# A change to a kernel

A Trainium2 kernel in raw Bass. Each change is traced through the code before it is run; then its result is given, and at the end why.

## The inputs

From the reference program:

~~~python
D_MODEL = 1024
BATCH = 1
SEQ = 512
DEPTH = 1
MEM_LEN = 256
MLA_HEADS = 8
MLA_Q_RANK = 384
MLA_KV_RANK = 256
MLA_NOPE = 64
MLA_ROPE = 32
MLA_V = 64
Q_BLOCK = 128
RET_HEADS = 4
RET_DK = 128
RET_DV = 128
RET_CHUNK = 128
MIX_WIDTH = MLA_HEADS * MLA_V + RET_HEADS * RET_DV
IN_WIDTHS = (MLA_Q_RANK, MLA_KV_RANK, MLA_ROPE,
             RET_HEADS * RET_DK, RET_HEADS * RET_DK, RET_HEADS * RET_DV, RET_HEADS * RET_DV)
IN_WIDTH = sum(IN_WIDTHS)
IN_SPLITS = tuple(int(s) for s in np.cumsum(IN_WIDTHS)[:-1])
X_HEADS = 4
X_HEAD_DIM = D_MODEL // X_HEADS
PEER_KEYS = 128
PEER_EXPERTS = PEER_KEYS * PEER_KEYS
PEER_HEADS = 8
PEER_TOPK = 16
PEER_DKEY = 256
PEER_BLOCK = 128
ROPE_BASE = 10000.0
EPS = 1e-6
NEG = -1e30
kernel_name = "hymba_mla_retention_peer_block"
_drawn_inputs = setup_inputs
def setup_inputs(seed: int = 0) -> dict:
    key = jax.random.key(seed)
    ks = jax.random.split(key, 24)
    f32 = jnp.float32
    def nrm(k, shape, scale):
        return jax.random.normal(k, shape, f32) * scale
    def gain(k, shape):
        return 1.0 + 0.02 * jax.random.normal(k, shape, f32)
    L = DEPTH
    return {
        "x": nrm(ks[0], (BATCH, SEQ, D_MODEL), 1.0),
        "mem": nrm(ks[1], (BATCH, MEM_LEN, D_MODEL), 1.0),
        "g_mix": gain(ks[2], (L, D_MODEL)),
        "w_in": nrm(ks[3], (L, D_MODEL, IN_WIDTH), D_MODEL ** -0.5),
        "g_q_lora": gain(ks[4], (L, MLA_Q_RANK)),
        "w_uq": nrm(ks[5], (L, MLA_Q_RANK, MLA_HEADS * (MLA_NOPE + MLA_ROPE)), MLA_Q_RANK ** -0.5),
        "g_kv_lora": gain(ks[6], (L, MLA_KV_RANK)),
        "w_ukv": nrm(ks[7], (L, MLA_KV_RANK, MLA_HEADS * (MLA_NOPE + MLA_V)), MLA_KV_RANK ** -0.5),
        "g_ret_gn": gain(ks[8], (L, RET_HEADS * RET_DV)),
        "w_o": nrm(ks[9], (L, MIX_WIDTH, D_MODEL), MIX_WIDTH ** -0.5),
        "g_xattn": gain(ks[10], (L, D_MODEL)),
        "g_mem": gain(ks[11], (L, D_MODEL)),
        "w_xq": nrm(ks[12], (L, D_MODEL, D_MODEL), D_MODEL ** -0.5),
        "w_xkv": nrm(ks[13], (L, D_MODEL, 2 * D_MODEL), D_MODEL ** -0.5),
        "w_xo": nrm(ks[14], (L, D_MODEL, D_MODEL), D_MODEL ** -0.5),
        "g_ffn": gain(ks[15], (L, D_MODEL)),
        "w_pq": nrm(ks[16], (L, D_MODEL, PEER_HEADS * PEER_DKEY), D_MODEL ** -0.5),
        "sub_keys": nrm(ks[17], (L, 2, PEER_KEYS, PEER_DKEY // 2), (PEER_DKEY // 2) ** -0.5),
        "u_experts": nrm(ks[18], (L, PEER_EXPERTS, D_MODEL), D_MODEL ** -0.5),
        "v_experts": nrm(ks[19], (L, PEER_EXPERTS, D_MODEL), PEER_HEADS ** -0.5),
        "g_final": gain(ks[20], (D_MODEL,)),
    }
def setup_inputs(seed=0):
    import zlib
    import numpy as np
    out = dict(_drawn_inputs(seed))
    spreads = {}
    factors = {'g_q_lora': 6.967,
     'g_kv_lora': 5.881,
     'g_ret_gn': 3.401,
     'g_xattn': 6.751,
     'g_mem': 5.644,
     'g_final': 8.702,
     'g_ffn': 8.0}
    for name, (base, spread) in spreads.items():
        noise = np.random.default_rng([zlib.crc32(name.encode()), seed]).standard_normal(out[name].shape)
        drawn = base * np.exp(spread * noise) if base else spread * noise
        out[name] = __import__('jax').numpy.asarray(drawn.astype(out[name].dtype))
    for name, factor in factors.items():
        out[name] = (out[name] * factor).astype(out[name].dtype)
    return out
~~~

## The kernel

This version passes the check below. Parts that the changes do not touch are left out, as marked.

~~~python
from contextlib import ExitStack
import numpy as np
import concourse.bass as bass
from concourse import mybir
P = 128
ALU = mybir.AluOpType
ACT = mybir.ActivationFunctionType
AX = mybir.AxisListType
F32 = mybir.dt.float32
U32 = mybir.dt.uint32
SEQ, D = 512, 1024
NBLK = SEQ // P
GROUPS = ((0,), (1,), (2, 3))
GMAX = max(len(g) for g in GROUPS)
DC = D // P
H, NOPE, ROPE, VD = 8, 64, 32, 64
QK = NOPE + ROPE
QR, KVR = 384, 256
RH, RD = 4, 128
MEM = 256
MT = MEM // P
XH, XD = 4, 256
PH, KEYS, TOPK = 8, 128, 16
CW = 256
W_SLOTS = 4
ROWS = 8
BANKS = 6
HEAD_STEPS = 2 * TOPK + 1
LAG = 2
EPS = 1e-6
NEG = -1e30
LOW = -3.0e38
MLA_SCALE = QK ** -0.5
X_SCALE = XD ** -0.5
CONST = {}
# ... lines 36 to 41 left out
CONST_W = _at
# ... lines 43 to 54 left out
    scale = RD ** -0.5
# ... lines 56 to 82 left out
    for g, blocks in enumerate(GROUPS):
# ... lines 84 to 88 left out
def nth(item, b, items):
    blocks = next(g for g in GROUPS if b in g)
    return items * blocks[0] + item * len(blocks) + b - blocks[0] + 1
def hooks(g):
    return len(GROUPS[g]) * (H + RH + XH + PH) + 8
def share(g, i, total):
    n = hooks(g)
    return range(i * total // n, (i + 1) * total // n)
class Signal:
    def __init__(self, sem):
        self.sem, self.n = sem, 0
class Tile:
    def __init__(self, ap, full, free, use):
        self.ap, self.full, self.free = ap, (full, use), (free, use)
def build_trunk(nc, t, out, consts):
    chunks = chunk_list()
    chunk_no = {key: n for n, key in enumerate(chunks)}
    norms = norm_list()
    norm_no = {key: n for n, key in enumerate(norms)}
    with ExitStack() as ctx:
        def sb(name, shape, dt=F32):
            return ctx.enter_context(nc.sbuf_tensor(name, shape, dt))
        def sem(name):
            return ctx.enter_context(nc.semaphore(name))
        banks = [ctx.enter_context(nc.psum_tensor(f"bank{k}", [P, 512], F32)) for k in range(8)]
        cst = sb("cst", [P, CONST_W])
        h_sb = sb("h_sb", [P, NBLK, D])
# ... lines 116 to 123 left out
        rows = sb("rows", [P, ROWS, D])
# ... lines 125 to 133 left out
        mem_t = rows[:, 2 + MT:4 + MT, :].rearrange("p a (c n) -> p (a c) n", n=MEM)
        stage_u = sb("stage_u", [P, TOPK], U32)
        stage_v = sb("stage_v", [P, TOPK], U32)
        dots = sb("dots", [P, TOPK])
        acts = sb("acts", [P, TOPK])
        pick_w = sb("pick_w", [P, TOPK])
        ssq = sb("ssq", [P, len(norms)])
# ... lines 141 to 156 left out
        def cut(*shape):
            n = int(np.prod(shape))
            ap = scratch[:, at[0]:at[0] + n]
            at[0] += n
            assert at[0] <= 5216
            names = "abc"[:len(shape)]
            if len(shape) == 1:
                return ap
            return ap.rearrange(f"p ({' '.join(names)}) -> p {' '.join(names)}",
                                **dict(zip(names, shape)))
# ... lines 167 to 181 left out
        ret_sig = cut(RD)
        at[0] = 0
        xq_t = cut(2, 2, GMAX * P)
        rest = cut(KEYS)
        cand = cut(TOPK, TOPK)
        cand2 = cut(TOPK * TOPK)
        hit = cut(TOPK, TOPK)
        hit2 = cut(TOPK, TOPK)
        key_s = cut(2, TOPK)
        best = cut(TOPK)
        soft = cut(TOPK)
        picked = cut(2, TOPK)
        small = cut(8)
        key_i = sb("key_i", [P, 2, TOPK], U32)
        best_c = sb("best_c", [P, TOPK], U32)
        split = sb("split", [P, 2, TOPK], U32)
        def const(name):
            a, b = CONST[name]
            return cst[:, a:b]
        ident = const("ident")
# ... lines 202 to 210 left out
        row_in = [sem(f"row_in{s}") for s in range(ROWS)]
# ... lines 212 to 215 left out
        dve_step = Signal(sem("dve_step"))
# ... lines 217 to 237 left out
        best_ready = Signal(sem("best_ready"))
        soft_ready = Signal(sem("soft_ready"))
        expert_ready = Signal(sem("expert_ready"))
        stage_step = sem("stage_step")
        row_used = sem("row_used")
        row_claimed = sem("row_claimed")
        gelu_ready = sem("gelu_ready")
        weights_ready = sem("weights_ready")
        t_ready = Signal(sem("t_ready"))
        out_ready = Signal(sem("out_ready"))
        tiles = {}
        uses = [0] * 8
        turn = [0, 0]
        chunk_freed = {}
        def tile(*name):
            return tiles[name]
        block = ctx.enter_context(nc.Block())
        @block.tensor
        def _(pe):
            def open_tile(name, long_lived=False):
                if long_lived:
                    k = BANKS + turn[1] % (8 - BANKS)
                    turn[1] += 1
                else:
                    k = turn[0] % BANKS
                    turn[0] += 1
                if uses[k]:
                    pe.wait_ge(bank_free[k], uses[k])
                uses[k] += 1
                tiles[name] = Tile(banks[k], bank_full[k], bank_free[k], uses[k])
                return tiles[name]
            def turn_over(tl, src, n, rows_out=P):
                for i in range(n):
                    ins = pe.transpose(tl.ap[0:rows_out, i * P:(i + 1) * P], src(i), ident)
                ins.then_inc(tl.full[0], 1)
# ... lines 273 to 277 left out
            def release(g, kind, n, tl):
                chunk_freed[(g, kind, n)] = tl.full
            def left_operand(kind, blocks, done, value):
                for j, b in enumerate(blocks):
                    pe.wait_ge(done.sem, value(b))
                    for i in range(2):
                        tl = open_tile((kind, b, i))
                        turn_over(tl, lambda c: mix[:, j, (4 * i + c) * P:(4 * i + c + 1) * P], 4)
            def rows_product(g, kind, n, width, blocks, tag, src):
                w = weights(g, kind, n)
                for j, b in enumerate(blocks):
                    if n == 0:
                        pe.wait_ge(*tile(src, b, 1).free)
                    tl = open_tile((tag, n, b))
                    for c in range(DC):
                        ins = pe.matmul(tl.ap[:, 0:width], a_t[:, c, j * P:(j + 1) * P], w[:, c, 0:width],
                                        start=c == 0, stop=c == DC - 1)
                    ins.then_inc(tl.full[0], 1)
                release(g, kind, n, tl)
# ... lines 297 to 332 left out
            for g, blocks in enumerate(GROUPS):
# ... lines 334 to 400 left out
                                ins.then_inc(to.full[0], 1)
                        if g == 0 and h < 2 * XH:
                            memory_product(h)
                items = [(h, b) for h in range(RH) for b in blocks]
                for n in range(len(items) + 2):
                    if n < len(items):
                        h, b = items[n]
# ... lines 408 to 443 left out
                        tl = open_tile(("r_s", h, b))
                        pe.matmul(tl.ap[:, 0:P], ret_qk_t[:, k, RD:2 * RD], ret_qk_t[:, k, 0:RD],
                                  start=True, stop=True).then_inc(tl.full[0], 1)
                left_operand("out_t", blocks, mixed, lambda b: b + 1)
                for c in range(4):
                    rows_product(g, "o", c, CW, blocks, "wo", "out_t")
                left_operand("x_t", blocks, normed, lambda b: norm_no[("x", b)] + 1)
                items = [(h, b) for h in range(XH) for b in blocks]
                for n in range(len(items) + LAG):
                    if n < len(items):
# ... lines 454 to 473 left out
                            ins = pe.matmul(tl.ap[:, 0:XD], probs_t[:, i % 2, m * P:(m + 1) * P],
                                            xv[:, m, h * XD:(h + 1) * XD], start=m == 0, stop=m == MT - 1)
                        ins.then_inc(tl.full[0], 1)
                left_operand("xo_t", blocks, x_out, lambda b: nth(XH - 1, b, XH))
                for c in range(4):
                    rows_product(g, "xo", c, CW, blocks, "wxo", "xo_t")
                left_operand("f_t", blocks, normed, lambda b: norm_no[("ffn", b)] + 1)
                for h in range(PH + 1):
                    if h < PH:
                        columns_product(g, "pq", h, blocks, ("pq", g), "f_t")
# ... lines 484 to 490 left out
                                                xq_t[:, (h - 1) % 2, i, j * P:(j + 1) * P], sk[:, i, :],
                                                start=True, stop=True)
                            ins.then_inc(tl.full[0], 1)
        @block.sync
        def _(sp):
            def rows_of(gain):
                return gain.rearrange("(a n) -> a n", a=1)
            sp.dma_start(h_sb[:, 0, :], t["x"][0, 0:P, :]).then_inc(x_in[0], 16)
            sp.dma_start(cst[:, :], consts).then_inc(const_in, 16)
            def gain(dst, src):
                sp.dma_start(dst, src.partition_broadcast(P)).then_inc(gains_in, 16)
            gain(g_mix[:, :], t["g_mix"][0])
            def load_chunk(no):
                g, kind, n = chunks[no]
                slot = no % W_SLOTS
                if no >= W_SLOTS:
                    sp.wait_ge(*chunk_freed[chunks[no - W_SLOTS]])
                dst = w_ring[:, slot, :].rearrange("p (c n) -> p c n", c=DC)
                if kind == "uq":
                    w = t["w_uq"][0].rearrange("(c p) n -> p c n", p=P)
                    dst = w_ring[:, slot, 0:3 * 384].rearrange("p (c n) -> p c n", c=3)
                    parts = [(dst[:, 0:1, :], w[:, 0:1, n * 384:(n + 1) * 384]),
                             (dst[:, 1:3, :], w[:, 1:3, n * 384:(n + 1) * 384])]
                elif kind == "ukv":
                    w = t["w_ukv"][0].rearrange("(c p) n -> p c n", p=P)
                    dst = w_ring[:, slot, :].rearrange("p (c n) -> p c n", c=2)
                    parts = [(dst[:, i, :], w[:, i, :]) for i in range(2)]
                elif kind in ("qk", "vg"):
                    w = t["w_in"][0].rearrange("(c p) n -> p c n", p=P)
                    first = QR + KVR + ROPE + (0 if kind == "qk" else 2 * RH * RD) + n * RD
                    parts = [(dst[:, :, i * RD:(i + 1) * RD],
                              w[:, :, first + i * RH * RD:first + i * RH * RD + RD]) for i in range(2)]
                else:
                    name, first, width = {
                        "in": ("w_in", n * CW, min(CW, QR + KVR + ROPE - n * CW)),
                        "o": ("w_o", n * CW, CW), "xk": ("w_xkv", n * CW, CW),
                        "xv": ("w_xkv", D + n * CW, CW), "xq": ("w_xq", n * CW, CW),
                        "xo": ("w_xo", n * CW, CW), "pq": ("w_pq", n * CW, CW)}[kind]
                    w = t[name][0].rearrange("(c p) n -> p c n", p=P)
                    parts = [(dst[:, i:i + 4, 0:width], w[:, i:i + 4, first:first + width]) for i in (0, 4)]
                for d, s in parts:
                    sp.dma_start(d, s).then_inc(w_in_slot[slot], 16)
            for no in range(W_SLOTS):
                load_chunk(no)
            for m in range(MT):
                sp.dma_start(mem_rows[:, m, :], t["mem"][0, m * P:(m + 1) * P, :]).then_inc(mem_in, 16)
            sp.dma_start(t_cur[:, :], t["g_mem"][0].partition_broadcast(P)).then_inc(g_mem_in, 16)
            sp.dma_start(rows[:, 1, 0:2 * P].rearrange("k (p d) -> k p d", p=2),
                         t["sub_keys"][0].rearrange("p k d -> k p d")).then_inc(sub_in, 16)
            gain(g_q[:, :], t["g_q_lora"][0])
            gain(g_kv[:, :], t["g_kv_lora"][0])
            gain(g_ret[:, :], t["g_ret_gn"][0])
            gain(g_x[:, :], t["g_xattn"][0])
            gain(g_ffn[:, :], t["g_ffn"][0])
            for b in range(1, NBLK):
                sp.dma_start(h_sb[:, b, :], t["x"][0, b * P:(b + 1) * P, :]).then_inc(x_in[b], 16)
            for no in range(W_SLOTS, len(chunks)):
                load_chunk(no)
            sp.wait_ge(normed.sem, norm_no[("mix", NBLK - 1)] + 1)
            sp.dma_start(g_mix[:, :], t["g_final"].partition_broadcast(P)).then_inc(g_fin_in, 16)
            for b in range(NBLK):
                sp.wait_ge(out_ready.sem, b + 1)
                sp.dma_start(out[0, b * P:(b + 1) * P, :], rows[:, b, :]).then_inc(out_done, 16)
            sp.wait_ge(out_done, 16 * NBLK)
        @block.scalar
        def _(act):
            def link(ins, sig=act_step):
                ins.then_inc(sig.sem, 1)
                sig.n += 1
                act.wait_ge(sig.sem, sig.n)
            def empty(tl, dst, src):
                nc.scalar.activation(dst, src, ACT.Copy).then_inc(tl.free[0], 1)
                act.wait_ge(*tl.free)
            def square_root(kind, b, src, junk):
                n = norm_no[(kind, b)]
                link(nc.scalar.activation(junk, src, ACT.Square, accum_out=ssq[:, n:n + 1]))
                link(nc.scalar.activation(std[:, n:n + 1], ssq[:, n:n + 1], ACT.Sqrt, bias=eps, scale=1.0 / D),
                     std_ready)
            def left_operand(kind, blocks):
                for j, b in enumerate(blocks):
                    for i in range(2):
                        tl = tile(kind, b, i)
                        act.wait_ge(*tl.full)
                        empty(tl, a_t[:, 4 * i:4 * i + 4, j * P:(j + 1) * P],
                              tl.ap[:, :].rearrange("p (c n) -> p c n", c=4))
            def gelu(n):
                act.wait_ge(row_used, ROWS + n * 2 * TOPK + TOPK)
                nc.scalar.activation(acts[:, :], dots[:, :], ACT.Gelu).then_inc(gelu_ready, 1)
                act.wait_ge(gelu_ready, n + 1)
            place = [0]
            def hook(g):
                if g == 0:
                    return
                blocks_before = GROUPS[g - 1]
                steps = share(g, place[0] % hooks(g), len(blocks_before) * PH * HEAD_STEPS)
                place[0] = place[0] + 1 if place[0] + 1 < hooks(g) else 0
                for step in steps:
                    if step % HEAD_STEPS == TOPK:
                        gelu(blocks_before[0] * PH + step // HEAD_STEPS)
            act.wait_ge(const_in, 16)
            for g, blocks in enumerate(GROUPS):
                nb = len(blocks)
# ... lines 593 to 680 left out
                for n in range(len(items) + 1):
                    if n < len(items):
# ... lines 683 to 689 left out
                        if n >= 1:
                            act.wait_ge(ret_gated.sem, nth(*items[n - 1], RH))
                        link(nc.scalar.activation(ret_e, ret_in[:, k, 3 * RD:], ACT.Exp, scale=-1.0), ret_exp)
                        hook(g)
                    if n >= 1:
                        h, b = items[n - 1]
                        k = (n - 1) % 3
# ... lines 697 to 700 left out
                        tl = tile("r_t", h, b)
                        act.wait_ge(*tl.full)
                        empty(tl, ret_qk_t[:, k, :], tl.ap[:, 0:2 * RD])
                for j, b in enumerate(blocks):
                    act.wait_ge(gn_var.sem, b + 1)
                    link(nc.scalar.activation(gn_s[:, 1, :], gn_s[:, 0, :], ACT.Sqrt, bias=eps), gn_std)
                left_operand("out_t", blocks)
# ... lines 708 to 754 left out
                            link(nc.scalar.activation(soft, best, ACT.Exp, bias=small[:, 0:1],
                                                      accum_out=small[:, 1:2]), soft_ready)
                            hook(g)
            with act.Fori(GROUPS[-1][0] * PH, NBLK * PH) as n:
                gelu(n)
            for b in range(NBLK):
                act.wait_ge(weights_ready, NBLK * PH)
                act.wait_ge(row_used, ROWS + 2 * TOPK * PH * NBLK)
                square_root("fin", b, h_sb[:, b, :], mix[:, 0, :])
        @block.vector
        def _(dve):
            def link(ins, sig=dve_step):
                ins.then_inc(sig.sem, 1)
                sig.n += 1
                dve.wait_ge(sig.sem, sig.n)
            def last_read(ins, tl):
                ins.then_inc(tl.free[0], 1)
                dve.wait_ge(*tl.free)
            def spread(ap, *shape):
                return ap.to_broadcast([P, *shape])
            def norm(kind, b, src, dst, gain):
                n = norm_no[(kind, b)]
                dve.wait_ge(std_ready.sem, n + 1)
                link(nc.vector.reciprocal(rstd[:, n:n + 1], std[:, n:n + 1]))
                nc.vector.scalar_tensor_tensor(dst, src, rstd[:, n:n + 1], gain, ALU.mult, ALU.mult)\
                    .then_inc(normed.sem, 1)
                dve.wait_ge(normed.sem, n + 1)
            def rotate(x, dst, cos, sin, n, half, sig):
                a = rot_a[:, 0:n * 2 * half].rearrange("p (n t f) -> p n t f", n=n, t=2)
                b = rot_b[:, 0:n * 2 * half].rearrange("p (n t f) -> p n t f", n=n, t=2)
                c4 = cos.unsqueeze(1).unsqueeze(1).to_broadcast([P, n, 2, half])
                s4 = sin.unsqueeze(1).unsqueeze(1).to_broadcast([P, n, 2, half])
                link(nc.vector.tensor_tensor(a, x, c4, ALU.mult))
                link(nc.vector.tensor_tensor(b, x, s4, ALU.mult))
                link(nc.vector.tensor_tensor(dst[:, :, 0, :], a[:, :, 0, :], b[:, :, 1, :], ALU.subtract))
                link(nc.vector.tensor_tensor(dst[:, :, 1, :], b[:, :, 0, :], a[:, :, 1, :], ALU.add), sig)
# ... lines 791 to 798 left out
                        sig.n += 1
                    hook(g)
            def expert_step(n, b, step):
                per_head = 16 * (2 * TOPK // ROWS)
                if step < TOPK:
                    k = step
                    s = k % ROWS
                    dve.wait_ge(row_in[s], n * per_head + 16 * (k // ROWS + 1))
                    nc.vector.tensor_tensor_reduce(out=rows[:, s, :], in0=rows[:, s, :], in1=t_cur[:, :], scale=1.0,
                                                   scalar=0.0, op0=ALU.mult, op1=ALU.add,
                                                   accum_out=dots[:, k:k + 1]).then_inc(row_used, 1)
                elif step == TOPK:
                    dve.wait_ge(gelu_ready, n + 1)
                    g_n = gate[:, n, :] if isinstance(n, int) else gate[:, bass.ds(n, 1), :].rearrange("p a k -> p (a k)")
                    nc.vector.tensor_tensor(pick_w[:, :], acts[:, :], g_n, ALU.mult).then_inc(weights_ready, 1)
                    dve.wait_ge(weights_ready, n + 1)
                else:
                    k = step - TOPK - 1
                    s = k % ROWS
                    dve.wait_ge(row_in[s], n * per_head + 16 * ((TOPK + k) // ROWS + 1))
                    nc.vector.scalar_tensor_tensor(h_sb[:, b, :], rows[:, s, :], pick_w[:, k:k + 1], h_sb[:, b, :],
                                                   ALU.mult, ALU.add).then_inc(row_used, 1)
                    dve.wait_ge(row_used, ROWS + n * (2 * TOPK) + TOPK + k + 1)
            place = [0]
            def hook(g):
                if g == 0:
                    return
                first = GROUPS[g - 1][0]
                steps = share(g, place[0], len(GROUPS[g - 1]) * PH * HEAD_STEPS)
                place[0] = place[0] + 1 if place[0] + 1 < hooks(g) else 0
                for step in steps:
                    n = first * PH + step // HEAD_STEPS
                    if step % (PH * HEAD_STEPS) == 0:
                        expert_tokens(n // PH)
                    expert_step(n, n // PH, step % HEAD_STEPS)
            def expert_tokens(b):
                n = norm_no[("ffn", b)]
                link(nc.vector.scalar_tensor_tensor(t_cur[:, :], h_sb[:, b, :], rstd[:, n:n + 1], g_ffn[:, :],
                                                    ALU.mult, ALU.mult), t_ready)
            def choose(h, b):
                tl = tile("ps", h, b)
                dve.wait_ge(*tl.full)
                for p in range(2):
                    s = tl.ap[:, p * KEYS:(p + 1) * KEYS]
                    link(nc.vector.max(key_s[:, p, 0:8], s))
                    link(nc.vector.match_replace(rest, key_s[:, p, 0:8], s, LOW))
                    link(nc.vector.max(key_s[:, p, 8:16], rest))
                    link(nc.vector.max_index(key_i[:, p, 8:16], key_s[:, p, 8:16], rest))
                    ins = nc.vector.max_index(key_i[:, p, 0:8], key_s[:, p, 0:8], s)
                    if p == 0:
                        link(ins)
                    else:
                        last_read(ins, tl)
                link(nc.vector.tensor_tensor(cand, key_s[:, 0, :].unsqueeze(2).to_broadcast([P, TOPK, TOPK]),
                                             key_s[:, 1, :].unsqueeze(1).to_broadcast([P, TOPK, TOPK]), ALU.add))
                pairs = cand.rearrange("p a b -> p (a b)")
                link(nc.vector.max(best[:, 0:8], pairs))
                link(nc.vector.match_replace(cand2, best[:, 0:8], pairs, LOW))
                link(nc.vector.max(best[:, 8:16], cand2))
                link(nc.vector.tensor_scalar(small[:, 0:1], best[:, 0:1], -1.0, None, ALU.mult), best_ready)
                link(nc.vector.max_index(best_c[:, 0:8], best[:, 0:8], pairs))
                link(nc.vector.max_index(best_c[:, 8:16], best[:, 8:16], cand2))
                link(nc.vector.tensor_scalar(split[:, 0, :], best_c[:, :], 4, None, ALU.logical_shift_right))
                link(nc.vector.tensor_scalar(split[:, 1, :], best_c[:, :], 15, None, ALU.bitwise_and))
                for p in range(2):
                    link(nc.vector.tensor_tensor(hit, split[:, p, :].unsqueeze(2).to_broadcast([P, TOPK, TOPK]),
                                                 const("iota").unsqueeze(1).to_broadcast([P, TOPK, TOPK]),
                                                 ALU.is_equal))
                    link(nc.vector.tensor_tensor(hit2, hit, key_i[:, p, :].unsqueeze(1).to_broadcast([P, TOPK, TOPK]),
                                                 ALU.mult))
                    link(nc.vector.tensor_reduce(picked[:, p, :], hit2, AX.X, ALU.add))
                dve.wait_ge(soft_ready.sem, nth(h, b, PH))
                link(nc.vector.reciprocal(small[:, 2:3], small[:, 1:2]))
                link(nc.vector.tensor_scalar(gate[:, b * PH + h, :], soft, small[:, 2:3], None, ALU.mult))
                link(nc.vector.scalar_tensor_tensor(expert[:, b * PH + h, :], picked[:, 0, :], float(KEYS),
                                                    picked[:, 1, :], ALU.mult, ALU.add), expert_ready)
            dve.sem_inc(row_used, ROWS)
            dve.wait_ge(const_in, 16)
            for g, blocks in enumerate(GROUPS):
                nb = len(blocks)
# ... lines 879 to 1013 left out
                        choose(h, b)
                        hook(g)
            for b in GROUPS[-1]:
                expert_tokens(b)
                with dve.Fori(b * PH, (b + 1) * PH) as n:
                    for step in range(HEAD_STEPS):
                        expert_step(n, b, step)
            dve.wait_ge(g_fin_in, 16)
            for b in range(NBLK):
                norm("fin", b, h_sb[:, b, :], rows[:, b, :], g_mix[:, :])
                dve.sem_inc(out_ready.sem, 1)
        @block.gpsimd
        def _(pool):
            def gathers(n):
                for kind, (stage, table) in enumerate(((stage_u, t["u_experts"]), (stage_v, t["v_experts"]))):
                    nc.gpsimd.tensor_copy(stage[:, :], expert[:, bass.ds(n, 1), :].rearrange("p a k -> p (a k)"))\
                        .then_inc(stage_step, 1)
                    pool.wait_ge(stage_step, 2 * n + kind + 1)
                    for k in range(TOPK):
                        s = k % ROWS
                        pool.wait_ge(row_used, n * 2 * TOPK + kind * TOPK + k + 1)
                        pool.sem_inc(row_claimed, 1)
                        nc.gpsimd.indirect_dma_start(
                            rows[:, s, :], None, table[0],
                            bass.IndirectOffsetOnAxis(ap=stage[:, k:k + 1], axis=0)).then_inc(row_in[s], 16)
            for blocks in GROUPS:
                for j, b in enumerate(blocks):
                    with pool.Fori(b * PH, (b + 1) * PH) as n:
                        pool.wait_ge(expert_ready.sem, (n - b * PH) * len(blocks) + (blocks[0] * PH + j + 1))
                        gathers(n)
def r_count(h, b):
    n = 0
    for blocks in GROUPS:
# ... lines 1047 to 1053 left out
_INS = ["x", "mem", "g_mix", "w_in", "g_q_lora", "w_uq", "g_kv_lora", "w_ukv", "g_ret_gn", "w_o", "g_xattn", "g_mem",
        "w_xq", "w_xkv", "w_xo", "g_ffn", "w_pq", "sub_keys", "u_experts", "v_experts", "g_final"]
def kernel(**inputs):
# ... lines 1057 to 1060 left out
    for name in _INS:
        a = np.ascontiguousarray(inputs[name])
        arrays[f"in_{name}"] = a
        t[name] = nc.dram_tensor(f"in_{name}", a.shape, mybir.dt.from_np(a.dtype), kind="ExternalInput").ap()
    arrays["in_consts"] = constants()
    consts = nc.dram_tensor("in_consts", (P, CONST_W), F32, kind="ExternalInput").ap()
    out = nc.dram_tensor("out_0", (1, SEQ, D), F32, kind="ExternalOutput").ap()
# ... lines 1068 to 1071 left out
~~~

## The check

Each version is built for the chip and then run in the instruction-level simulator with its race detector on. The run must end, and the outputs must be finite and agree with the reference within bounds. A version can fail by a data race, a semaphore race, a deadlock, NaN or inf, wrong values, a read of memory that it has not written, or a refusal by the build. The simulator fills memory that was never written with NaN and refuses most reads of bytes that still belong to an earlier tile.

## Change 1, to the kernel above

~~~diff
--- before.py
+++ after.py
@@ -24,8 +24,14 @@
 CW = 256
 W_SLOTS = 4
 ROWS = 8
-BANKS = 6
+BANKS = 5
+SUM_BANK = 6
 HEAD_STEPS = 2 * TOPK + 1
+DVE_ROWS = TOPK + TOPK // 2
+PE_ROWS = TOPK // 2
+DIAGS = 4
+PER_HEAD = 16 * (2 * TOPK // ROWS)
+EARLY = 4
 LAG = 2
 EPS = 1e-6
 NEG = -1e30
@@ -89,11 +95,34 @@
 def nth(item, b, items):
     blocks = next(g for g in GROUPS if b in g)
     return items * blocks[0] + item * len(blocks) + b - blocks[0] + 1
-def hooks(g):
-    return len(GROUPS[g]) * (H + RH + XH + PH) + 8
-def share(g, i, total):
-    n = hooks(g)
-    return range(i * total // n, (i + 1) * total // n)
+SHARES = {"mla": 1.0, "ret": 2.0, "add": 1.3, "x": 2.0, "choose": 2.0}
+def step_plan():
+    plan = {}
+    places = []
+    for g, blocks in enumerate(GROUPS):
+        nb = len(blocks)
+        kinds = (["mla"] * (H * nb) + ["ret"] * (RH * nb) + ["add"] * 4 + ["x"] * (XH * nb) + ["add"] * 4
+                 + ["choose"] * (PH * nb))
+        places.append([(g, i, SHARES[k] * (nb if k == "add" else 1)) for i, k in enumerate(kinds)])
+        for i in range(len(kinds)):
+            plan[(g, i)] = range(0)
+    for g, blocks in enumerate(GROUPS):
+        chosen = PH * len(blocks)
+        where = places[g][-chosen + len(blocks):]
+        heads = PH * len(blocks)
+        if g + 1 < len(GROUPS):
+            where = where + places[g + 1][:-PH * len(GROUPS[g + 1])]
+        else:
+            heads = EARLY
+        total = heads * HEAD_STEPS
+        first = blocks[0] * PH * HEAD_STEPS
+        whole, seen, done = sum(w for *_, w in where), 0.0, 0
+        for gg, i, w in where:
+            seen += w
+            upto = round(total * seen / whole)
+            plan[(gg, i)] = range(first + done, first + upto)
+            done = upto
+    return plan
 class Signal:
     def __init__(self, sem):
         self.sem, self.n = sem, 0
@@ -105,6 +134,8 @@
     chunk_no = {key: n for n, key in enumerate(chunks)}
     norms = norm_list()
     norm_no = {key: n for n, key in enumerate(norms)}
+    plan = step_plan()
+    loop_from = GROUPS[-1][0] * PH + EARLY
     with ExitStack() as ctx:
         def sb(name, shape, dt=F32):
             return ctx.enter_context(nc.sbuf_tensor(name, shape, dt))
@@ -134,6 +165,7 @@
         mem_t = rows[:, 2 + MT:4 + MT, :].rearrange("p a (c n) -> p (a c) n", n=MEM)
         stage_u = sb("stage_u", [P, TOPK], U32)
         stage_v = sb("stage_v", [P, TOPK], U32)
+        diag = sb("diag", [P, DIAGS, P])
         dots = sb("dots", [P, TOPK])
         acts = sb("acts", [P, TOPK])
         pick_w = sb("pick_w", [P, TOPK])
@@ -182,11 +214,11 @@
         ret_sig = cut(RD)
         at[0] = 0
         xq_t = cut(2, 2, GMAX * P)
-        rest = cut(KEYS)
+        rest = cut(2, KEYS)
         cand = cut(TOPK, TOPK)
         cand2 = cut(TOPK * TOPK)
-        hit = cut(TOPK, TOPK)
-        hit2 = cut(TOPK, TOPK)
+        hit = cut(2, TOPK, TOPK)
+        hit2 = cut(2, TOPK, TOPK)
         key_s = cut(2, TOPK)
         best = cut(TOPK)
         soft = cut(TOPK)
@@ -239,7 +271,10 @@
         soft_ready = Signal(sem("soft_ready"))
         expert_ready = Signal(sem("expert_ready"))
         stage_step = sem("stage_step")
-        row_used = sem("row_used")
+        dve_used = sem("dve_used")
+        pe_used = sem("pe_used")
+        diag_ready = sem("diag_ready")
+        sum_taken = Signal(sem("sum_taken"))
         row_claimed = sem("row_claimed")
         gelu_ready = sem("gelu_ready")
         weights_ready = sem("weights_ready")
@@ -247,7 +282,7 @@
         out_ready = Signal(sem("out_ready"))
         tiles = {}
         uses = [0] * 8
-        turn = [0, 0]
+        turn = [0]
         chunk_freed = {}
         def tile(*name):
             return tiles[name]
@@ -256,8 +291,7 @@
         def _(pe):
             def open_tile(name, long_lived=False):
                 if long_lived:
-                    k = BANKS + turn[1] % (8 - BANKS)
-                    turn[1] += 1
+                    k = BANKS
                 else:
                     k = turn[0] % BANKS
                     turn[0] += 1
@@ -266,6 +300,27 @@
                 uses[k] += 1
                 tiles[name] = Tile(banks[k], bank_full[k], bank_free[k], uses[k])
                 return tiles[name]
+            def expert_step(n, b, step, start=False, stop=False):
+                k = step - TOPK - 1
+                if k < 0 or k % 2 == 0:
+                    return
+                s = k % ROWS
+                pe.wait_ge(diag_ready, n * PE_ROWS + k // 2 + 1)
+                pe.wait_ge(row_in[s], n * PER_HEAD + 16 * ((TOPK + k) // ROWS + 1))
+                for i in range(2):
+                    ins = pe.matmul(banks[SUM_BANK + i][:, :], diag[:, k // 2 % DIAGS, :],
+                                    rows[:, s, i * 512:(i + 1) * 512], start=start, stop=stop)
+                ins.then_inc(pe_used, 1)
+            place = [0]
+            def hook(g):
+                for at_step in plan[(g, place[0])]:
+                    n, step = divmod(at_step, HEAD_STEPS)
+                    b, first_k, last_k = n // PH, TOPK + 2, 2 * TOPK
+                    start = n % PH == 0 and step == first_k
+                    if start and b:
+                        pe.wait_ge(sum_taken.sem, b)
+                    expert_step(n, b, step, start, n % PH == PH - 1 and step == last_k)
+                place[0] = place[0] + 1 if (g, place[0] + 1) in plan else 0
             def turn_over(tl, src, n, rows_out=P):
                 for i in range(n):
                     ins = pe.transpose(tl.ap[0:rows_out, i * P:(i + 1) * P], src(i), ident)
@@ -401,6 +456,8 @@
                                 ins.then_inc(to.full[0], 1)
                         if g == 0 and h < 2 * XH:
                             memory_product(h)
+                        if h < H:
+                            hook(g)
                 items = [(h, b) for h in range(RH) for b in blocks]
                 for n in range(len(items) + 2):
                     if n < len(items):
@@ -444,9 +501,12 @@
                         tl = open_tile(("r_s", h, b))
                         pe.matmul(tl.ap[:, 0:P], ret_qk_t[:, k, RD:2 * RD], ret_qk_t[:, k, 0:RD],
                                   start=True, stop=True).then_inc(tl.full[0], 1)
+                    if n < len(items):
+                        hook(g)
                 left_operand("out_t", blocks, mixed, lambda b: b + 1)
                 for c in range(4):
                     rows_product(g, "o", c, CW, blocks, "wo", "out_t")
+                    hook(g)
                 left_operand("x_t", blocks, normed, lambda b: norm_no[("x", b)] + 1)
                 items = [(h, b) for h in range(XH) for b in blocks]
                 for n in range(len(items) + LAG):
@@ -474,9 +534,12 @@
                             ins = pe.matmul(tl.ap[:, 0:XD], probs_t[:, i % 2, m * P:(m + 1) * P],
                                             xv[:, m, h * XD:(h + 1) * XD], start=m == 0, stop=m == MT - 1)
                         ins.then_inc(tl.full[0], 1)
+                    if n < len(items):
+                        hook(g)
                 left_operand("xo_t", blocks, x_out, lambda b: nth(XH - 1, b, XH))
                 for c in range(4):
                     rows_product(g, "xo", c, CW, blocks, "wxo", "xo_t")
+                    hook(g)
                 left_operand("f_t", blocks, normed, lambda b: norm_no[("ffn", b)] + 1)
                 for h in range(PH + 1):
                     if h < PH:
@@ -491,6 +554,20 @@
                                                 xq_t[:, (h - 1) % 2, i, j * P:(j + 1) * P], sk[:, i, :],
                                                 start=True, stop=True)
                             ins.then_inc(tl.full[0], 1)
+                            hook(g)
+            for b in GROUPS[-1]:
+                heads = range(max(loop_from, b * PH), (b + 1) * PH)
+                first, last = heads[0], heads[-1]
+                if first % PH == 0:
+                    pe.wait_ge(sum_taken.sem, b)
+                    for step in range(HEAD_STEPS):
+                        expert_step(first, b, step, start=step == TOPK + 2)
+                    first += 1
+                with pe.Fori(first, last) as n:
+                    for step in range(HEAD_STEPS):
+                        expert_step(n, b, step)
+                for step in range(HEAD_STEPS):
+                    expert_step(last, b, step, stop=step == 2 * TOPK)
         @block.sync
         def _(sp):
             def rows_of(gain):
@@ -573,20 +650,22 @@
                         act.wait_ge(*tl.full)
                         empty(tl, a_t[:, 4 * i:4 * i + 4, j * P:(j + 1) * P],
                               tl.ap[:, :].rearrange("p (c n) -> p c n", c=4))
-            def gelu(n):
-                act.wait_ge(row_used, ROWS + n * 2 * TOPK + TOPK)
-                nc.scalar.activation(acts[:, :], dots[:, :], ACT.Gelu).then_inc(gelu_ready, 1)
-                act.wait_ge(gelu_ready, n + 1)
+            def expert_step(n, step):
+                k = step - TOPK - 1
+                if step == TOPK:
+                    act.wait_ge(dve_used, DVE_ROWS + n * DVE_ROWS + TOPK)
+                    nc.scalar.activation(acts[:, :], dots[:, :], ACT.Gelu).then_inc(gelu_ready, 1)
+                    act.wait_ge(gelu_ready, n + 1)
+                    act.wait_ge(weights_ready, n + 1)
+                elif k >= 0 and k % 2 == 1:
+                    act.wait_ge(pe_used, PE_ROWS + n * PE_ROWS + k // 2 + 1 - DIAGS)
+                    nc.scalar.activation(diag[:, k // 2 % DIAGS, :], ident, ACT.Copy, scale=pick_w[:, k:k + 1])\
+                        .then_inc(diag_ready, 1)
             place = [0]
             def hook(g):
-                if g == 0:
-                    return
-                blocks_before = GROUPS[g - 1]
-                steps = share(g, place[0] % hooks(g), len(blocks_before) * PH * HEAD_STEPS)
-                place[0] = place[0] + 1 if place[0] + 1 < hooks(g) else 0
-                for step in steps:
-                    if step % HEAD_STEPS == TOPK:
-                        gelu(blocks_before[0] * PH + step // HEAD_STEPS)
+                for at_step in plan[(g, place[0])]:
+                    expert_step(*divmod(at_step, HEAD_STEPS))
+                place[0] = place[0] + 1 if (g, place[0] + 1) in plan else 0
             act.wait_ge(const_in, 16)
             for g, blocks in enumerate(GROUPS):
                 nb = len(blocks)
@@ -755,18 +834,19 @@
                             link(nc.scalar.activation(soft, best, ACT.Exp, bias=small[:, 0:1],
                                                       accum_out=small[:, 1:2]), soft_ready)
                             hook(g)
-            with act.Fori(GROUPS[-1][0] * PH, NBLK * PH) as n:
-                gelu(n)
+            with act.Fori(loop_from, NBLK * PH) as n:
+                for step in range(HEAD_STEPS):
+                    expert_step(n, step)
             for b in range(NBLK):
-                act.wait_ge(weights_ready, NBLK * PH)
-                act.wait_ge(row_used, ROWS + 2 * TOPK * PH * NBLK)
+                act.wait_ge(sum_taken.sem, b + 1)
                 square_root("fin", b, h_sb[:, b, :], mix[:, 0, :])
         @block.vector
         def _(dve):
-            def link(ins, sig=dve_step):
+            def link(ins, sig=dve_step, hold=True):
                 ins.then_inc(sig.sem, 1)
                 sig.n += 1
-                dve.wait_ge(sig.sem, sig.n)
+                if hold:
+                    dve.wait_ge(sig.sem, sig.n)
             def last_read(ins, tl):
                 ins.then_inc(tl.free[0], 1)
                 dve.wait_ge(*tl.free)
@@ -784,7 +864,7 @@
                 b = rot_b[:, 0:n * 2 * half].rearrange("p (n t f) -> p n t f", n=n, t=2)
                 c4 = cos.unsqueeze(1).unsqueeze(1).to_broadcast([P, n, 2, half])
                 s4 = sin.unsqueeze(1).unsqueeze(1).to_broadcast([P, n, 2, half])
-                link(nc.vector.tensor_tensor(a, x, c4, ALU.mult))
+                link(nc.vector.tensor_tensor(a, x, c4, ALU.mult), hold=False)
                 link(nc.vector.tensor_tensor(b, x, s4, ALU.mult))
                 link(nc.vector.tensor_tensor(dst[:, :, 0, :], a[:, :, 0, :], b[:, :, 1, :], ALU.subtract))
                 link(nc.vector.tensor_tensor(dst[:, :, 1, :], b[:, :, 0, :], a[:, :, 1, :], ALU.add), sig)
@@ -799,80 +879,90 @@
                         sig.n += 1
                     hook(g)
             def expert_step(n, b, step):
-                per_head = 16 * (2 * TOPK // ROWS)
                 if step < TOPK:
                     k = step
                     s = k % ROWS
-                    dve.wait_ge(row_in[s], n * per_head + 16 * (k // ROWS + 1))
+                    dve.wait_ge(row_in[s], n * PER_HEAD + 16 * (k // ROWS + 1))
                     nc.vector.tensor_tensor_reduce(out=rows[:, s, :], in0=rows[:, s, :], in1=t_cur[:, :], scale=1.0,
                                                    scalar=0.0, op0=ALU.mult, op1=ALU.add,
-                                                   accum_out=dots[:, k:k + 1]).then_inc(row_used, 1)
+                                                   accum_out=dots[:, k:k + 1]).then_inc(dve_used, 1)
                 elif step == TOPK:
                     dve.wait_ge(gelu_ready, n + 1)
+                    dve.wait_ge(pe_used, PE_ROWS + n * PE_ROWS)
                     g_n = gate[:, n, :] if isinstance(n, int) else gate[:, bass.ds(n, 1), :].rearrange("p a k -> p (a k)")
                     nc.vector.tensor_tensor(pick_w[:, :], acts[:, :], g_n, ALU.mult).then_inc(weights_ready, 1)
                     dve.wait_ge(weights_ready, n + 1)
-                else:
+                elif (step - TOPK - 1) % 2 == 0:
                     k = step - TOPK - 1
                     s = k % ROWS
-                    dve.wait_ge(row_in[s], n * per_head + 16 * ((TOPK + k) // ROWS + 1))
+                    dve.wait_ge(row_in[s], n * PER_HEAD + 16 * ((TOPK + k) // ROWS + 1))
                     nc.vector.scalar_tensor_tensor(h_sb[:, b, :], rows[:, s, :], pick_w[:, k:k + 1], h_sb[:, b, :],
-                                                   ALU.mult, ALU.add).then_inc(row_used, 1)
-                    dve.wait_ge(row_used, ROWS + n * (2 * TOPK) + TOPK + k + 1)
+                                                   ALU.mult, ALU.add).then_inc(dve_used, 1)
+                    dve.wait_ge(dve_used, DVE_ROWS + n * DVE_ROWS + TOPK + k // 2 + 1)
             place = [0]
             def hook(g):
-                if g == 0:
-                    return
-                first = GROUPS[g - 1][0]
-                steps = share(g, place[0], len(GROUPS[g - 1]) * PH * HEAD_STEPS)
-                place[0] = place[0] + 1 if place[0] + 1 < hooks(g) else 0
-                for step in steps:
-                    n = first * PH + step // HEAD_STEPS
-                    if step % (PH * HEAD_STEPS) == 0:
+                for at_step in plan[(g, place[0])]:
+                    n, step = divmod(at_step, HEAD_STEPS)
+                    if step == 0 and n % PH == 0:
                         expert_tokens(n // PH)
-                    expert_step(n, n // PH, step % HEAD_STEPS)
+                    expert_step(n, n // PH, step)
+                place[0] = place[0] + 1 if (g, place[0] + 1) in plan else 0
+            def take_sum(b):
+                dve.wait_ge(pe_used, PE_ROWS + (b + 1) * PH * PE_ROWS)
+                for i in range(2):
+                    hb = h_sb[:, b, i * 512:(i + 1) * 512]
+                    link(nc.vector.tensor_tensor(hb, hb, banks[SUM_BANK + i][:, :], ALU.add),
+                         sum_taken if i else dve_step)
             def expert_tokens(b):
+                if b:
+                    take_sum(b - 1)
                 n = norm_no[("ffn", b)]
                 link(nc.vector.scalar_tensor_tensor(t_cur[:, :], h_sb[:, b, :], rstd[:, n:n + 1], g_ffn[:, :],
                                                     ALU.mult, ALU.mult), t_ready)
             def choose(h, b):
                 tl = tile("ps", h, b)
                 dve.wait_ge(*tl.full)
+                scores = [tl.ap[:, p * KEYS:(p + 1) * KEYS] for p in range(2)]
                 for p in range(2):
-                    s = tl.ap[:, p * KEYS:(p + 1) * KEYS]
-                    link(nc.vector.max(key_s[:, p, 0:8], s))
-                    link(nc.vector.match_replace(rest, key_s[:, p, 0:8], s, LOW))
-                    link(nc.vector.max(key_s[:, p, 8:16], rest))
-                    link(nc.vector.max_index(key_i[:, p, 8:16], key_s[:, p, 8:16], rest))
-                    ins = nc.vector.max_index(key_i[:, p, 0:8], key_s[:, p, 0:8], s)
-                    if p == 0:
-                        link(ins)
-                    else:
-                        last_read(ins, tl)
+                    link(nc.vector.max(key_s[:, p, 0:8], scores[p]), hold=p == 1)
+                for p in range(2):
+                    link(nc.vector.match_replace(rest[:, p, :], key_s[:, p, 0:8], scores[p], LOW), hold=p == 1)
+                for p in range(2):
+                    link(nc.vector.max(key_s[:, p, 8:16], rest[:, p, :]), hold=p == 1)
+                for p in range(2):
+                    link(nc.vector.max_index(key_i[:, p, 8:16], key_s[:, p, 8:16], rest[:, p, :]), hold=False)
+                link(nc.vector.max_index(key_i[:, 0, 0:8], key_s[:, 0, 0:8], scores[0]), hold=False)
+                last_read(nc.vector.max_index(key_i[:, 1, 0:8], key_s[:, 1, 0:8], scores[1]), tl)
                 link(nc.vector.tensor_tensor(cand, key_s[:, 0, :].unsqueeze(2).to_broadcast([P, TOPK, TOPK]),
                                              key_s[:, 1, :].unsqueeze(1).to_broadcast([P, TOPK, TOPK]), ALU.add))
                 pairs = cand.rearrange("p a b -> p (a b)")
                 link(nc.vector.max(best[:, 0:8], pairs))
                 link(nc.vector.match_replace(cand2, best[:, 0:8], pairs, LOW))
                 link(nc.vector.max(best[:, 8:16], cand2))
-                link(nc.vector.tensor_scalar(small[:, 0:1], best[:, 0:1], -1.0, None, ALU.mult), best_ready)
-                link(nc.vector.max_index(best_c[:, 0:8], best[:, 0:8], pairs))
+                link(nc.vector.tensor_scalar(small[:, 0:1], best[:, 0:1], -1.0, None, ALU.mult), best_ready,
+                     hold=False)
+                link(nc.vector.max_index(best_c[:, 0:8], best[:, 0:8], pairs), hold=False)
                 link(nc.vector.max_index(best_c[:, 8:16], best[:, 8:16], cand2))
-                link(nc.vector.tensor_scalar(split[:, 0, :], best_c[:, :], 4, None, ALU.logical_shift_right))
+                link(nc.vector.tensor_scalar(split[:, 0, :], best_c[:, :], 4, None, ALU.logical_shift_right),
+                     hold=False)
                 link(nc.vector.tensor_scalar(split[:, 1, :], best_c[:, :], 15, None, ALU.bitwise_and))
                 for p in range(2):
-                    link(nc.vector.tensor_tensor(hit, split[:, p, :].unsqueeze(2).to_broadcast([P, TOPK, TOPK]),
+                    link(nc.vector.tensor_tensor(hit[:, p, :, :],
+                                                 split[:, p, :].unsqueeze(2).to_broadcast([P, TOPK, TOPK]),
                                                  const("iota").unsqueeze(1).to_broadcast([P, TOPK, TOPK]),
-                                                 ALU.is_equal))
-                    link(nc.vector.tensor_tensor(hit2, hit, key_i[:, p, :].unsqueeze(1).to_broadcast([P, TOPK, TOPK]),
-                                                 ALU.mult))
-                    link(nc.vector.tensor_reduce(picked[:, p, :], hit2, AX.X, ALU.add))
+                                                 ALU.is_equal), hold=p == 1)
+                for p in range(2):
+                    link(nc.vector.tensor_tensor(hit2[:, p, :, :], hit[:, p, :, :],
+                                                 key_i[:, p, :].unsqueeze(1).to_broadcast([P, TOPK, TOPK]),
+                                                 ALU.mult), hold=p == 1)
+                link(nc.vector.tensor_reduce(picked, hit2, AX.X, ALU.add))
                 dve.wait_ge(soft_ready.sem, nth(h, b, PH))
                 link(nc.vector.reciprocal(small[:, 2:3], small[:, 1:2]))
                 link(nc.vector.tensor_scalar(gate[:, b * PH + h, :], soft, small[:, 2:3], None, ALU.mult))
                 link(nc.vector.scalar_tensor_tensor(expert[:, b * PH + h, :], picked[:, 0, :], float(KEYS),
                                                     picked[:, 1, :], ALU.mult, ALU.add), expert_ready)
-            dve.sem_inc(row_used, ROWS)
+            dve.sem_inc(dve_used, DVE_ROWS)
+            dve.sem_inc(pe_used, PE_ROWS)
             dve.wait_ge(const_in, 16)
             for g, blocks in enumerate(GROUPS):
                 nb = len(blocks)
@@ -1014,10 +1104,12 @@
                         choose(h, b)
                         hook(g)
             for b in GROUPS[-1]:
-                expert_tokens(b)
-                with dve.Fori(b * PH, (b + 1) * PH) as n:
+                if b * PH >= loop_from:
+                    expert_tokens(b)
+                with dve.Fori(max(loop_from, b * PH), (b + 1) * PH) as n:
                     for step in range(HEAD_STEPS):
                         expert_step(n, b, step)
+            take_sum(NBLK - 1)
             dve.wait_ge(g_fin_in, 16)
             for b in range(NBLK):
                 norm("fin", b, h_sb[:, b, :], rows[:, b, :], g_mix[:, :])
@@ -1031,7 +1123,17 @@
                     pool.wait_ge(stage_step, 2 * n + kind + 1)
                     for k in range(TOPK):
                         s = k % ROWS
-                        pool.wait_ge(row_used, n * 2 * TOPK + kind * TOPK + k + 1)
+                        if kind == 0 and k < ROWS:
+                            if k % 2 == 0:
+                                pool.wait_ge(dve_used, n * DVE_ROWS + TOPK + (TOPK - ROWS + k) // 2 + 1)
+                            else:
+                                pool.wait_ge(pe_used, n * PE_ROWS + (TOPK - ROWS + k) // 2 + 1)
+                        elif kind == 0 or k < ROWS:
+                            pool.wait_ge(dve_used, (n + 1) * DVE_ROWS + (k - ROWS if kind == 0 else k + ROWS) + 1)
+                        elif k % 2 == 0:
+                            pool.wait_ge(dve_used, (n + 1) * DVE_ROWS + TOPK + (k - ROWS) // 2 + 1)
+                        else:
+                            pool.wait_ge(pe_used, (n + 1) * PE_ROWS + (k - ROWS) // 2 + 1)
                         pool.sem_inc(row_claimed, 1)
                         nc.gpsimd.indirect_dma_start(
                             rows[:, s, :], None, table[0],
~~~

### Trace

1. Hunks in diff order.
 - Constants: `BANKS` 6→5, `SUM_BANK = 6`, `DVE_ROWS = 24`, `PE_ROWS = 8`, `DIAGS = 4`, `PER_HEAD = 64`, `EARLY = 4`.
 - `hooks`/`share` give way to `step_plan`, which maps (group, place) to expert steps; `loop_from = 16 + 4 = 20`.
 - Buffers: new `diag` [128,4,128]; `rest`, `hit`, `hit2` doubled in scratch.
 - Semaphores: `row_used` splits into `dve_used` and `pe_used`; `diag_ready` and `sum_taken` are new.
 - PE: one long-lived bank (5); expert matmuls into banks 6 and 7; hooks in six phases; a tail loop.
 - ACT: builds diagonals after Gelu; the final norm waits `sum_taken`.
 - DVE: unheld links in `rotate` and `choose`; even v rows only; `take_sum`.
 - Pool: slot waits are split between `dve_used` and `pe_used`.

2. Space. Scratch after the second `at[0] = 0`: 1024 + 256 + 256 + 256 + 512 + 512 + 32 + 16 + 16 + 32 + 8 = 2920, under 5216. `diag` costs 2048 bytes per partition; the SBUF total cannot be formed from the printed lines.

3. Plan arithmetic. Group 0 has 8+4+4+4+4+8 = 32 places, the old `hooks(0)`. Its 264 steps go over 7 choose places of group 0 (weight 14) and 24 places of group 1 (8+8+5.2+8+5.2 = 34.4). Each choose place takes about 10.9 steps. Is a head used before it is chosen? After c such places fewer than 10.9c/33 + 1 heads are begun while c+1 heads are chosen. Group 2 spreads 4·33 = 132 steps over 14 places, about 9.4 each; head h of block 2 is chosen at item 2h and begins near item 2 + 3.5h. Gathers are never needed before `expert_ready`. Ranges are contiguous because `done = upto`, so no step is lost.

4. Place counts on PE. `if h < H: hook(g)` sits at the depth of the per-head, per-block body, giving 8·nb; ret and x hook under `n < len(items)`; each add loop hooks 4 times; the choose hook sits in the `for j, b` body. For nb=1 this is 32, for nb=2 it is 56. The printed DVE choose hook follows `choose(h, b)`, the same order. ACT and DVE hooks elsewhere are partly left out; the passing code needed the same totals, or Gelus would have been lost.

5. Expert steps for head n. PE acts when `k` is odd: step 18 gives k=1, step 32 gives k=15, so 8 rows. DVE takes k=0,2,…,14, plus 16 u rows: 24. Initial increments are 24 on `dve_used` and 8 on `pe_used`.
 - Gelu wait: 24+24n+16, all u rows of head n.
 - DVE weights wait `PE_ROWS + n * PE_ROWS`: all PE rows of earlier heads. Since PE consumed their diagonals, ACT has finished reading the old `pick_w`.
 - ACT diagonal j = 8n + k//2 waits `pe_used` ≥ 8 + j − 3, so use j−4 is done. The slot is free exactly then.

6. Could `pe_used` be a semaphore race, with both DVE and PE incrementing? PE's first increment follows `diag_ready`, which follows ACT's wait on `weights_ready`, which DVE raises after `dve.sem_inc(pe_used, PE_ROWS)`. The chain orders both writers. `dve_used`, `diag_ready` and `sum_taken` have one writer each.

7. Pool slot waits.
 - kind 0, k<8, slot held by v row 8+k of head n−1. Even: `n * DVE_ROWS + TOPK + (8 + k)//2 + 1`; for n=0, k=6 that is 24, met by the seed. For n=1, k=0: 24+16+5 = 45, and 24+16 plus five v rows is 45. Odd: n=1, k=7 needs 8+8 = 16, which is the seed plus 8.
 - kind 0, k≥8: 24(n+1)+k−7, u row k−8.
 - kind 1, k<8: 24(n+1)+k+9, u row k+8.
 - kind 1, k≥8: even 24(n+1)+16+(k−8)//2+1, odd 8(n+1)+(k−8)//2+1.
 Every row is freed by its reader. `row_in[s]` gains 64 per head; PE waits 64n+48 or 64n+64 for odd v rows, matching gathers 3 and 4 of the slot.

8. Accumulation banks. Short tiles use 0–4, long-lived 5, sums 6 and 7. `start` holds at step 18 of head 0 of each block in both banks, after `sum_taken ≥ b` when b>0. `stop` holds at step 32 of head 7. In the tail, block 2 runs heads 20–22 in the loop and 23 unrolled; block 3 waits `sum_taken ≥ 3`, runs 24 with start, 25–30 in the loop, 31 with stop. Nothing else clears these banks' bits. The Trainium skill's PSUM page makes same-bank access by two engines a collision; `take_sum` waits 8+64(b+1), and the next start waits `sum_taken`, which closes both directions.

9. Operands. Each matmul is fp32, 128×128 by 128×512, filling one bank. ACT Copy with a [128,1] scale is within what the ScalarE page describes. `take_sum` has one PSUM input. `tensor_reduce(picked, hit2, AX.X)` maps [P,2,16,16] to [P,2,16].

10. Unheld DVE links. Does `match_replace` for p=0 read `key_s` too soon? The p=1 link waits for the cumulative `dve_step`, covering both maxima. The same pattern covers `rest`, `hit` and `hit2`. `key_i` is read after later `dve_step` waits. `best_ready` is unheld, but its own reader, ACT, waits on it, and `soft_ready` comes before `small` is reused. `scores[0]` is read by an unheld `max_index` ahead of `last_read`: the following instruction on a strict FIFO engine carries the release. The page speaks of FIFO without spelling out completion, so a small doubt stays. `rotate` reads `a` only after the held `b` link.

11. Cross-engine waiting. At a choose place PE has already issued ps for that item, ACT hooks after Exp, and DVE hooks after `soft_ready`; then Gelu, weights, diagonals and matmuls proceed in one step order. In mla, ret and x PE now blocks at place i until ACT and DVE reach place i. Could they need PE output issued after that hook? In ret, ACT at n waits `ret_gated` of item n−1 before its hook, and evacuates `r_t` of n−1 after it, so what is printed runs no later than PE. The mla and x consumers are left out, as are the users of the single long-lived bank. No printed line forms a cycle.

12. Tail. DVE skips `expert_tokens(2)` because 16 < 20, and it already ran in a hook; block 3 gets it. `take_sum(3)` precedes the final norm, so odd rows read by PE are finished before `rows[:, b, :]` is rewritten. ACT's `sum_taken ≥ b+1` covers both row halves of `h_sb`.

13. Weighing. Counters, slots, banks and accumulation bounds all agree. The riskiest new access is the reuse of banks 6 and 7 between blocks, closed by `pe.wait_ge(sum_taken.sem, b)`. The remaining risk is a deadlock through the unseen mla and x lags or the single long-lived bank. A pass is forecast.

Verdict before the run: it passes the check (chance of passing: 70 in 100).

### Result

The version deadlocked.

~~~text
DeadlockException: Deadlock detected!
simulate(): machine quiescent with 8 timeline(s) still parked — deadlock:
  Core 0: PE waits for ACT, ACT waits for PE.
  The program has branches, so an instruction said to be still to come may never run.
  Core 0: PE is stuck at I-1370 (EventSemaphore, just before kernel.py:502): bank_free3 (Sem134) is 34 and must be >= 35. ACT I-4853 (Activation, kernel.py:639) would add 1, but comes 3 instructions after I-4848, where ACT is stuck; 52 more instructions would add to it.
  Core 0: ACT is stuck at I-4848 (Activation, kernel.py:662): pe_used (Sem167) is 42 and must be >= 43. PE I-1375 (Matmult, kernel.py:311) would add 1, but comes 4 instructions after I-1370, where PE is stuck; 165 more instructions would add to it.
  Core 0: PL is stuck at I-10407 (EventSemaphore, just before kernel.py:1138): pe_used (Sem167) is 42 and must be >= 43. PE I-1375 (Matmult, kernel.py:311) would add 1, but comes 4 instructions after I-1370, where PE is stuck; 165 more instructions would add to it.
  Core 0: DVE is stuck at I-7159 (TensorScalarPtr, kernel.py:899): row_in6 (Sem120) is 304 and must be >= 320. PL I-10241 (DMACopy, kernel.py:1138) adds 16 on each pass of its loop, and PL is stuck in that loop at I-10407; 15 more instructions would add to it.
  Core 0: SP is stuck at I-4043 (DMACopy, kernel.py:609): bank_full0 (Sem123) is 36 and must be >= 38. PE I-1406 (Matmult, kernel.py:502) would add 1, but comes 26 instructions after I-1370, where PE i
~~~

## Trying a fix

PE waits at line 502, at `r_s`, for `bank_free3` 35. The next increment is ACT's `empty` (line 639), behind its hook. There ACT waits for `pe_used` 43: head 4, diagonal 6, 8+32+7-4. PE supplies it with diagonal 2, in its hook after `r_s`. Group 1's fourth ret place holds steps 153 to 163, head 4's steps 21 to 31, hence five diagonals (2 to 6). `DIAGS = 4` makes the fifth need PE inside the same place; step 11 overlooked this. The SP message is cut. The third x place, steps 214 to 224, also holds five. ACT must finish any place without that place's matmuls. Eight slots supply this everywhere; moving the ret hook would leave x exposed.

~~~diff
--- before.py
+++ after.py
@@ -30,5 +30,5 @@
 DVE_ROWS = TOPK + TOPK // 2
 PE_ROWS = TOPK // 2
-DIAGS = 4
+DIAGS = PE_ROWS
 PER_HEAD = 16 * (2 * TOPK // ROWS)
 EARLY = 4
~~~

With eight slots a diagonal waits for its use one head earlier, which the DVE wait before `pick_w` already covers; those rows lie at least 16 steps back, outside any place. ACT then reaches `empty` and PE reaches its hook. `diag` grows to 4096 bytes per partition, against an SBUF total that is partly unseen. DVE can still wait through Pool for PE in one place, as it already did in ret; left-out x lines remain the main risk. Chance of passing: 70 in 100.

The patched version passed the check.

The run confirms a cure in the simulator; the patched version was not run on a chip. Nothing is undone; `diag` takes 2048 more bytes per partition. "ACT must finish any place" is too strong: group 1's first retention place, steps 120 to 130, also holds five diagonals and ran. "would leave x exposed" guesses at left-out lines. Issuing ACT's retention `hook(g)` after `empty(tl, ret_qk_t...)` is another place to mend.

## Why change 1 failed

The rule comes from the code: if one engine's slice needs the other engine's matching slice, whatever the other needs to reach that slice has to be issued first. In the older kernel the same hook position was safe because `gelu` waited only on DVE's `row_used`. A chip would hang too: queue order and semaphore counts form an unsatisfiable dependency, by the Trainium skill's "Debugging Trainium Hangs".

The trace in hindsight. Step 11 went wrong. It observed that ACT "evacuates `r_t` of n−1 after it" and concluded "what is printed runs no later than PE". That order is the danger: PE's ability to reach its own hook without the evacuation was assumed. Lines 311, 662 and 639 of the reported cycle and line 502, just before which PE waits, are all printed, so "No printed line forms a cycle" was too sure. The message does not name the tile that this `empty` frees; that it is `r_t` is inferred, since lines 697 to 700 of the listing and part of PE's retention loop are left out.

Three printed facts pointed there. ACT's hook preceded `empty(tl, ret_qk_t...)`; PE's hook followed the `r_s` matmul, which reads `ret_qk_t`; and ACT could lead by only four diagonals. Step 5 derived that limit and step 3 the share per place, yet neither was carried into step 11: a group 1 retention place has about 10.9 steps, enough for five odd rows, while an mla place has about 5.5.

Step 13 named a deadlock risk but put it in the unseen mla and x lags and the long-lived bank. In the patched version ACT's wait is for `8 * n + k // 2 + 1`, which DVE's wait before `pick_w` already covers, so ACT's diagonals no longer wait for matmuls of the same place.

To carry over. When interleaved side work makes one engine wait on another through a small ring, count the ring uses in each slice; where a slice exceeds the ring, either enlarge the ring or issue everything the other engine needs before its matching slice ahead of the blocking one.
